# A change to a kernel

A Trainium2 kernel in raw Bass for eight cores. Each change is traced through the code before it is run; then its result is given, and at the end why.

## The inputs

From the reference program:

~~~python
D_MODEL = 1024
BATCH = 8
SEQ = 2048
DEPTH = 2
D_MIX = D_MODEL
DN_HEADS = 4
DN_DK = 128
DN_DV = 128
DN_CONV = 4
DN_CHUNK = 64
DN_WIDTH = DN_HEADS * DN_DV
DN_KEY_WIDTH = DN_HEADS * DN_DK
GLA_HEADS = 4
GLA_DK = 64
GLA_DV = 128
GLA_GATE_RANK = 16
GLA_TAU = 16.0
GLA_CHUNK = 16
GLA_WIDTH = GLA_HEADS * GLA_DV
GLA_KEY_WIDTH = GLA_HEADS * GLA_DK
IN_SIZES = (DN_KEY_WIDTH, DN_KEY_WIDTH, DN_WIDTH,
            DN_WIDTH,
            DN_HEADS, DN_HEADS,
            GLA_KEY_WIDTH, GLA_KEY_WIDTH, GLA_WIDTH,
            GLA_WIDTH,
            GLA_GATE_RANK)
D_IN_PROJ = 3 * 512 + 512 + 4 + 4 + 256 + 256 + 512 + 512 + 16
DEEPNORM_ALPHA = (2.0 * DEPTH) ** 0.25
DEEPNORM_BETA = (8.0 * DEPTH) ** -0.25
NORM_EPS = 1e-6
def setup_inputs(seed: int = 0) -> dict:
    key = jax.random.key(seed)
    ks = jax.random.split(key, 12)
    f32 = jnp.float32
    x = jax.random.normal(ks[0], (BATCH, SEQ, D_MODEL), f32)
    col_scale = jnp.concatenate([
        jnp.ones((2 * DN_KEY_WIDTH,), f32),
        jnp.full((DN_WIDTH,), DEEPNORM_BETA, f32),
        jnp.ones((DN_WIDTH + 2 * DN_HEADS + 2 * GLA_KEY_WIDTH,), f32),
        jnp.full((GLA_WIDTH,), DEEPNORM_BETA, f32),
        jnp.ones((GLA_WIDTH + GLA_GATE_RANK,), f32)])
    w_in = jax.random.normal(ks[1], (DEPTH, D_MODEL, D_IN_PROJ), f32) * (D_MODEL ** -0.5) * col_scale
    conv_w = jax.random.normal(ks[2], (DEPTH, DN_CONV, DN_KEY_WIDTH * 2 + DN_WIDTH), f32) * (DN_CONV ** -0.5)
    dn_a_log = jnp.log(jax.random.uniform(ks[3], (DEPTH, DN_HEADS), f32, 1.0, 16.0))
    dt = jnp.exp(jax.random.uniform(ks[4], (DEPTH, DN_HEADS), f32, math.log(1e-3), math.log(1e-1)))
    dn_dt_bias = dt + jnp.log(-jnp.expm1(-dt))
    gla_gate_w2 = jax.random.normal(ks[5], (DEPTH, GLA_GATE_RANK, GLA_KEY_WIDTH), f32) * (GLA_GATE_RANK ** -0.5)
    gla_gate_b = 0.1 * jax.random.normal(ks[6], (DEPTH, GLA_KEY_WIDTH), f32)
    dn_norm_g = 1.0 + 0.02 * jax.random.normal(ks[7], (DEPTH, DN_DV), f32)
    gla_norm_g = 1.0 + 0.02 * jax.random.normal(ks[8], (DEPTH, GLA_DV), f32)
    w_out = jax.random.normal(ks[9], (DEPTH, D_MIX, D_MODEL), f32) * (D_MIX ** -0.5) * DEEPNORM_BETA
    ln_g = 1.0 + 0.02 * jax.random.normal(ks[10], (DEPTH, D_MODEL), f32)
    ln_b = 0.02 * jax.random.normal(ks[11], (DEPTH, D_MODEL), f32)
    return {"x": x, "w_in": w_in, "conv_w": conv_w, "dn_a_log": dn_a_log,
            "dn_dt_bias": dn_dt_bias, "gla_gate_w2": gla_gate_w2, "gla_gate_b": gla_gate_b,
            "dn_norm_g": dn_norm_g, "gla_norm_g": gla_norm_g, "w_out": w_out,
            "ln_g": ln_g, "ln_b": ln_b}
~~~

## The kernel

This version passes the check below. Parts that the changes do not touch are left out, as marked.

~~~python
import contextlib
import numpy as np
import concourse.bass as bass
import concourse.mybir as mybir
from concourse.bass_utils import run_bass_kernel_spmd
F32 = mybir.dt.float32
F32R = mybir.dt.float32r
BF16 = mybir.dt.bfloat16
ALU = mybir.AluOpType
AF = mybir.ActivationFunctionType
T = 2048
D = 1024
KC = 8
DEPTH = 2
NCH = 16
NU = DEPTH * NCH
D_IN = 3608
ALPHA = (2.0 * DEPTH) ** 0.25
EPS = 1e-6
NEG = -30000.0
NSLAB = 9
NSLOT = 11
FIRST, LAST = -4, NU + 1
SEMS = (
    "consts_ready", "params_in", "w8_in", "w2_in", "w8_ready", "nA_exp", "nA_ready", "dtb_ready", "gb_ready", "gain_ready",
    "ln_in", "xa_in0", "xa_in1", "xa_in2", "xa_in3", "xr_in0", "xr_in1", "stored0", "stored1",
    "a0_filled", "a0_read", "a1_filled", "a1_read",
    "halo_set", "halo_kept", "dgw_ready",
    "sq_ready", "e8_ready", "sp_ready", "lnk_ready", "g_ready", "neglbr_ready", "cc_ready", "E_ready",
    "et_filled", "et_ready", "ets_ready", "o1_filled", "z_filled", "z_ready", "kk_filled", "qk_filled", "tr_filled",
    "kvp_ready", "u_ready", "x0_ready", "sq16_ready", "attn_ready", "S_filled", "o2_filled", "o1_scaled", "ot_ready", "S32_ready", "Sbf_ready",
    "ltr_filled", "l_ready", "lev_filled", "lu_ready", "x_ready", "t32_filled", "t32_ready", "x1t_ready", "x12a_filled", "x64_ready", "mt_filled", "mt_ready", "x12_filled", "tt_ready",
    "w_filled", "wT_ready",
    "ga_filled", "ga_ready", "ktr_filled", "ktok_ready", "kv_filled", "R_ready", "gS_ready", "go_filled",
    "ssqD_ready", "ssqG_ready", "vD_ready", "vG_ready", "rsD_ready", "rsG_ready", "ogD_ready", "ogG_ready",
    "oT_filled", "oTd_ready", "oT_ready",
    "bn_ready", "mv_ready", "ve_ready", "rstd_ready", "ln_centred", "ln_done",
    "lf_ready", "gcum_ready", "ep_ready", "en_ready", "elast_ready", "state_zero", "ones_ready", "ident_ready", "identbf_ready", "keep_ones",
)
SLAB_COLS = (512, 0, 1024, 2056, 2568, 1536, 3080)
K_, Q_, V_, GQK_, VG_, Z_, ZG_, WO0_, WO1_ = range(NSLAB)
def a_order(it):
    even = it % 2 == 0
    a1 = -2 <= it <= NU - 3
    a2 = 0 <= it < NU
    out = 1 <= it <= NU
    names = []
    def use(name, when):
        if when:
            names.append(name)
    use("SM", -1 <= it < NU - 1)
    use("PJ0", a1)
    use("VG", a2)
    use("BT", a2)
    use("CUM", -1 <= it < NU - 1)
    use("PJ1", a1)
    use("Z", a2)
    use("CV0", a1)
    use("PJ2", a1)
    use("CV1", a1)
    use("ZG", a2)
    use("PJ3", a1)
    use("CV2", a1 and even)
    use("OP0", out)
    use("CV3", a1 and even)
    use("OP1", out)
    use("GR", a1 and even)
    use("XT", it <= NU - 5)
    use("GT", a1 and even)
    return names
A_USE = {}
for _it in range(FIRST, LAST + 1):
    for _name in a_order(_it):
        A_USE[_name, _it] = len(A_USE)
def build(layers):
    nc = bass.Bass("TRN2", target_bir_lowering=False)
    def din(name, shape):
        return nc.dram_tensor(name, list(shape), F32, kind="ExternalInput").ap()
    x_d = din("x", [T, D])
    w_in_d = din("w_in", [DEPTH, D, D_IN])
    conv_d = din("conv_wt", [128, DEPTH, 12, 4])
    alog_d = din("dn_a_log", [DEPTH, 4])
    dtb_d = din("dn_dt_bias", [DEPTH, 4])
    w2_d = din("gla_gate_w2", [DEPTH, 16, 256])
    gb_d = din("gate_b_t", [128, DEPTH, 2])
    gain_d = din("norm_g_t", [128, 2, DEPTH])
    w_out_d = din("w_out", [DEPTH, D, D])
    lng_d = din("ln_g", [DEPTH, D])
    lnb_d = din("ln_b", [DEPTH, D])
    y_d = nc.dram_tensor("y", [T, D], F32, kind="ExternalOutput").ap()
    x1_d = nc.dram_tensor("x1", [T, D], F32, kind="Internal").ap()
    with contextlib.ExitStack() as st:
        def sb(name, shape, dt=F32):
            return st.enter_context(nc.sbuf_tensor(name, list(shape), dt))
        S = {name: st.enter_context(nc.semaphore(name)) for name in SEMS}
        w_in = [st.enter_context(nc.semaphore("w_in%d" % i)) for i in range(NSLOT)]
        w = sb("w", [128, NSLOT, KC, 512], BF16)
        w8 = sb("w8", [128, DEPTH, KC, 24], BF16)
        w2 = sb("w2", [16, DEPTH, 256], BF16)
        xT = sb("xT", [128, 3, KC, 256], BF16)
        xa = sb("xa", [128, 4, D], BF16)
        xr = sb("xr", [128, 2, D])
        raw = sb("raw", [128, 2, 2, 260], F32R)
# ... lines 104 to 114 left out
        ET = sb("ET", [128, 4, 128])
        V = [sb("V%d" % i, [128, 4, 96]) for i in range(2)]
        U = sb("U", [128, 4, 128])
        LL = sb("LL", [128, 4, 64])
        XF = sb("XF", [128, 4, 64])
        BO = sb("BO", [128, 4, 64])
# ... lines 121 to 124 left out
        TT = sb("TT", [128, 2, 4, 128], BF16)
# ... lines 126 to 147 left out
        ident_bf = sb("ident_bf", [128, 128], BF16)
# ... lines 149 to 173 left out
        E = sb("E", [128, 3, 16])
# ... lines 175 to 182 left out
        def ps(name):
            return st.enter_context(nc.psum_tensor(name, [128, 512], F32))
        A = [ps("A0"), ps("A1")]
        I = [ps("I0"), ps("I1")]
        P = ps("P")
        TB = ps("TB")
        RA = ps("RA")
        RO = ps("RO")
        def h4(ap):
            return ap.rearrange("p (h c) -> p h c", h=4)
        def h2(ap):
            return ap.rearrange("p (h c) -> p h c", h=2)
        lev_bank = I[0][:, 0:384].rearrange("p (h c) -> p h c", h=4)
        def col4(ap, width=128):
            return ap.unsqueeze(2).broadcast_to([128, 4, width])
        def layer(n):
            return n // NCH
        def chunk_sl(n):
            return slice((n % 2) * 128, (n % 2) * 128 + 128)
        def a_bank(name, it):
            return A[A_USE[name, it] % 2]
        def a_filled(name, it):
            k = A_USE[name, it]
            return S["a%d_filled" % (k % 2)], k // 2 + 1
        def a_read(name, it):
            k = A_USE[name, it]
            return S["a%d_read" % (k % 2)], k // 2 + 1
        def a_sem(name, it, what):
            return S["a%d_%s" % (A_USE[name, it] % 2, what)]
        def w_slab(l, s):
            return w[:, (NSLAB * l + s) % NSLOT]
        def w_loaded(l, s):
            i = NSLAB * l + s
            return w_in[i % NSLOT], 16 * (i // NSLOT + 1)
        def sp_prog(e):
            def params(out, in_):
                e.dma_start(out=out, in_=in_).then_inc(S["params_in"], 16)
            params(alog[:], alog_d.rearrange("l h -> (l h)").partition_broadcast(128))
            params(dtb[:], dtb_d.rearrange("l h -> (l h)").partition_broadcast(128))
            params(ngb[:], gb_d)
            params(gain[:], gain_d)
            params(convw[:], conv_d)
            e.wait_ge(*w_loaded(0, GQK_))
            for n in range(NU + 2):
                if n < NU:
                    c = n % NCH
                    src = x_d if layer(n) == 0 else x1_d
                    if n >= 2:
                        e.wait_ge(S["stored%d" % (n % 2)], 16 * (n // 2))
                    if layer(n):
                        e.wait_ge(S["stored%d" % (n % 2)], 16 * ((n - NCH) // 2 + 1))
                    e.dma_start(out=xr[:, n % 2, :], in_=src[c * 128:(c + 1) * 128, :]).then_inc(S["xr_in%d" % (n % 2)], 16)
                if n % NCH == 0 and n < NU:
                    l = layer(n)
                    if l:
                        e.wait_ge(S["ln_done"], NCH * l)
                    e.dma_start(out=lng[:], in_=lng_d[l].partition_broadcast(128)).then_inc(S["ln_in"], 16)
                    e.dma_start(out=lnb[:], in_=lnb_d[l].partition_broadcast(128)).then_inc(S["ln_in"], 16)
                o = n - 1
                if 0 <= o < NU:
                    dst = x1_d if layer(o) == 0 else y_d
                    c = o % NCH
                    e.wait_ge(S["ln_done"], o + 1)
                    e.dma_start(out=dst[c * 128:(c + 1) * 128, :], in_=xr[:, o % 2, :]).then_inc(S["stored%d" % (o % 2)], 16)
            e.wait_ge(S["stored0"], 16 * (NU // 2))
            e.wait_ge(S["stored1"], 16 * (NU // 2))
        def pool_prog(e):
            def tt(out, in0, in1, op):
                return e.tensor_tensor(out=out, in0=in0, in1=in1, op=op)
            def load_x(n):
                if not 0 <= n < NU:
                    return
                src = x_d if layer(n) == 0 else x1_d
                c = n % NCH
                if n >= 4:
                    e.wait_ge(*a_filled("XT", n - 8))
                if layer(n):
                    e.wait_ge(S["stored%d" % (c % 2)], 16 * (c // 2 + 1))
                e.dma_start(out=xa[:, n % 4, :], in_=src[c * 128:(c + 1) * 128, :]).then_inc(S["xa_in%d" % (n % 4)], 16)
            def load_w(l, s):
                if s < WO0_:
                    src = w_in_d[l].rearrange("(k p) c -> p k c", p=128)[:, :, SLAB_COLS[s]:SLAB_COLS[s] + 512]
                else:
                    src = w_out_d[l].rearrange("(k p) c -> p k c", p=128)[:, :, (s - WO0_) * 512:(s - WO0_ + 1) * 512]
                e.dma_start(out=w_slab(l, s), in_=src).then_inc(w_in[(NSLAB * l + s) % NSLOT], 16)
            def select(out, in_, base, cm, stp, cmp, fill, n=128):
                return e.affine_select(out=out, in_=in_, pattern=[[stp, n]], base=base, channel_multiplier=cm,
                                       compare_op=cmp, fill=fill)
            load_x(0)
            load_x(1)
            load_w(0, K_)
            def constants():
                e.memset(ET[:, 0, :], 0.0)
                e.memset(ET[:, 2, :], 1.0).then_inc(S["ones_ready"], 1)
                e.wait_ge(S["ones_ready"], 1)
                select(ident[:], ET[:, 2, :], 0, -1, 1, ALU.is_equal, 0.0)
                select(maskLE[:], ET[:, 2, :], 0, -1, 1, ALU.is_ge, 0.0)
                select(ET[:, 1, :], ET[:, 0, :], 0, -1, 1, ALU.is_ge, NEG).then_inc(S["ident_ready"], 1)
                e.wait_ge(S["ident_ready"], 1)
                e.tensor_copy(out=ident_bf[:], in_=ident[:]).then_inc(S["identbf_ready"], 1)
            def scaled_params():
                e.tensor_copy(out=dtb16[:, :, 4:8], in_=dtb[:]).then_inc(S["dtb_ready"], 1)
                e.tensor_scalar(out=ngb[:], in0=ngb[:], scalar1=-1.0, scalar2=None, op0=ALU.mult).then_inc(S["gb_ready"], 1)
                e.tensor_scalar(out=gain[:], in0=gain[:], scalar1=128.0 ** 0.5, scalar2=None,
                                op0=ALU.mult).then_inc(S["gain_ready"], 1)
                e.wait_ge(S["nA_exp"], 1)
                e.tensor_scalar(out=nA[:], in0=nA[:], scalar1=-1.0, scalar2=None, op0=ALU.mult).then_inc(S["nA_ready"], 1)
                e.wait_ge(S["w8_in"], 32 * DEPTH)
                e.tensor_scalar(out=w8[:, :, :, 0:4], in0=w8[:, :, :, 0:4], scalar1=-1.0, scalar2=None,
                                op0=ALU.mult).then_inc(S["w8_ready"], 1)
                e.wait_ge(S["nA_ready"], 1)
# ... lines 294 to 324 left out
            def unit(it, k):
                b = it // 2 + 1
                return 6 * b + (k if it % 2 == 0 else 4 + k)
            def conv_of(u):
                b, i = divmod(u, 6)
                return ("CV%d" % (i % 4), 2 * b - 2 + i // 4)
            def halo_in(it, k):
                u = unit(it, k)
                b, i = divmod(u, 6)
                if u >= 2:
                    e.wait_ge(*a_filled(*conv_of(u - 2)))
                if b % 8 == 0:
                    ins = e.tensor_copy(out=raw[:, u % 2, :, 1:4], in_=zero3[:])
                else:
                    e.wait_ge(S["halo_kept"], 6 * (b - 1) + i + 1)
                    ins = e.tensor_copy(out=raw[:, u % 2, :, 1:4], in_=halo[:, i])
                ins.then_inc(S["halo_set"], 1)
            def conv_weights(it, k):
                u = unit(it, k)
                b, i = divmod(u, 6)
                tile = (4, 0, 8)[i // 2] + 2 * (i % 2)
                if u >= 2:
                    e.wait_ge(*a_filled(*conv_of(u - 2)))
                cw = convw[:, b // 8, tile:tile + 2, :].rearrange("p a j -> p (a j)")
                tt(dgw[:, u % 2], ident[:].unsqueeze(1).broadcast_to([128, 8, 128]),
                   cw.unsqueeze(2).broadcast_to([128, 8, 128]), ALU.mult).then_inc(S["dgw_ready"], 1)
            def halo_out(it, k):
                u = unit(it, k)
                e.wait_ge(*a_read("PJ%d" % k, it))
                e.wait_ge(S["halo_set"], u + 1)
                e.tensor_copy(out=halo[:, u % 6], in_=raw[:, u % 2, :, 257:260]).then_inc(S["halo_kept"], 1)
            for it in range(FIRST, LAST + 1):
# ... lines 357 to 375 left out
                if it == 13:
                    e.wait_ge(*a_filled("PJ1", 12))
                    load_w(1, V_)
                    e.wait_ge(*a_filled("PJ3", 12))
                    load_w(1, GQK_)
                if it == 14:
                    e.wait_ge(*a_filled("PJ1", 13))
                    load_w(1, VG_)
                    e.wait_ge(*a_filled("PJ3", 13))
                    load_w(1, Z_)
                if has_p:
# ... lines 387 to 431 left out
                if it == 15:
                    e.wait_ge(*a_filled("VG", 15))
                    load_w(1, ZG_)
                    e.wait_ge(*a_filled("Z", 15))
                    load_w(1, WO0_)
                    e.wait_ge(*a_filled("ZG", 15))
                    load_w(1, WO1_)
                if -1 <= it <= NU - 3 and not even:
                    b = it // 2 + 1
                    e.wait_ge(S["ep_ready"], b + 1)
                    if b >= 3:
                        e.wait_ge(S["gS_ready"], 2 * b - 4)
                        e.wait_ge(S["R_ready"], 2 * b - 3)
                    src = gA[:].rearrange("p (a c t) -> p c a t", a=2, c=2)[:, :, :, 127]
                    e.tensor_copy(out=elast[:, b % 3], in_=src).then_inc(S["elast_ready"], 1)
                if 0 <= it + 2 < NU:
                    q = it + 2
                    e.wait_ge(*a_read("CV3", 2 * (q // 2) - 2))
                    if q:
                        e.wait_ge(*a_filled("SM", it))
                    kc = kT[:, (q // 2) % 2, :, chunk_sl(q)]
                    qc = qT[:, (q // 2) % 2, :, chunk_sl(q)]
                    tt(sqs[:, 0], kc, kc, ALU.mult)
                    tt(sqs[:, 1], qc, qc, ALU.mult).then_inc(S["sq_ready"], 1)
                if has_r:
                    e.wait_ge(S["mv_ready"], r + 1)
                    e.tensor_scalar(out=ve, in0=mv[:, 1:2], scalar1=EPS, scalar2=None, op0=ALU.add).then_inc(S["ve_ready"], 1)
                    e.wait_ge(S["ve_ready"], r + 1)
                    tt(rstd, ve, mhalf[:, 0:1], ALU.pow).then_inc(S["rstd_ready"], 1)
        def pe_prog(e):
            def mm(out, lhsT, rhs, start=True, stop=True):
                return e.matmul(out, lhsT=lhsT, rhs=rhs, start=start, stop=stop)
            def a_free(name, it):
                k = A_USE[name, it]
                if k >= 2:
                    e.wait_ge(S["a%d_read" % (k % 2)], k // 2)
            def pj(it, k, h0=0, h1=2):
                b = it // 2 + 1
                l = b // 8
                if it % 2 == 0:
                    s, c0 = (K_, Q_)[k // 2], (k % 2) * 256
                    if k == 0:
                        e.wait_ge(*a_read("XT", 2 * b - 3))
                else:
                    s, c0 = (V_, GQK_)[k // 2], (k % 2) * 256
                if h0 == 0:
                    if k % 2 == 0:
                        e.wait_ge(*w_loaded(l, s))
                    a_free("PJ%d" % k, it)
                bank = a_bank("PJ%d" % k, it)
                ws = w_slab(l, s)
                for hh in range(h0, h1):
                    for kc in range(KC):
                        ins = mm(bank[:, hh * 256:(hh + 1) * 256], ws[:, kc, c0 + hh * 128:c0 + (hh + 1) * 128],
                                 xT[:, b % 3, kc, :], start=(kc == 0), stop=(kc == KC - 1))
                if h1 == 2:
                    ins.then_inc(a_sem("PJ%d" % k, it, "filled"), 1)
            def conv(it, k):
                b = it // 2 + 1
                u = 6 * b + (k if it % 2 == 0 else 4 + k)
                name = "CV%d" % k
                e.wait_ge(S["dgw_ready"], u + 1)
                e.wait_ge(S["halo_set"], u + 1)
                e.wait_ge(*a_read("PJ%d" % k, it))
                a_free(name, it)
                bank = a_bank(name, it)
                for hh in range(2):
                    for j in range(4):
                        ins = mm(bank[:, hh * 256:(hh + 1) * 256], dgw[:, u % 2, hh * 4 + j, :],
                                 raw[:, u % 2, hh, 1 + j:257 + j], start=(j == 0), stop=(j == 3))
                ins.then_inc(a_sem(name, it, "filled"), 1)
            def token_major(name, it, s):
                n = it
                l = layer(n)
                e.wait_ge(*w_loaded(l, s))
                a_free(name, it)
                bank = a_bank(name, it)
                for kc in range(KC):
                    ins = mm(bank[:, :], xT[:, (n // 2) % 3, kc, chunk_sl(n)], w_slab(l, s)[:, kc, :],
                             start=(kc == 0), stop=(kc == KC - 1))
                ins.then_inc(a_sem(name, it, "filled"), 1)
            def out_proj(it, half, k0, k1):
                r = it - 1
                l = layer(r)
                name = "OP%d" % half
                bank = a_bank(name, it)
                if k0 == 0:
                    e.wait_ge(S["oTd_ready"], r + 1)
                    e.wait_ge(*w_loaded(l, WO0_ + half))
                    a_free(name, it)
                for kc in range(k0, k1):
                    if kc == 4:
                        e.wait_ge(S["oT_ready"], r + 1)
                    ins = mm(bank[:, :], oT[:, kc, :], w_slab(l, WO0_ + half)[:, kc, :],
                             start=(kc == 0), stop=(kc == KC - 1))
                if k1 == KC:
                    ins.then_inc(a_sem(name, it, "filled"), 1)
            def level(n, lev):
                src = V[(lev - 1) % 2]
                e.wait_ge(*((S["l_ready"], n + 1) if lev == 1 else (S["lu_ready"], 4 * n + lev - 1)))
                if lev == 2:
# ... lines 533 to 535 left out
                for h in range(4):
# ... lines 537 to 543 left out
                    if lev <= 4:
                        for lo in (0, 32, 64, 96):
# ... lines 546 to 548 left out
                            else:
                                ins = mm(lev_bank[p, h, 0:32], src[p, h, 32:64], src[p, h, 0:32])
                ins.then_inc(S["lev_filled"], 1)
            def join_32(n):
                e.wait_ge(S["x_ready"], 4 * n + 4)
                for h in range(4):
                    c = slice(h * 32, (h + 1) * 32)
                    for lo in (0, 64):
                        x1, x2 = slice(lo, lo + 32), slice(lo + 32, lo + 64)
                        mm(I[0][x1, c], LL[x2, h, 0:32], XF[x2, h, 32:64])
                        ins = mm(I[1][x1, c], XF[x1, h, 0:32], idc32[x1, :])
                ins.then_inc(S["t32_filled"], 1)
            def joined_32(n):
                e.wait_ge(S["t32_ready"], n + 1)
                e.wait_ge(S["x1t_ready"], n + 1)
                for h in range(4):
                    for lo in (0, 64):
                        x1 = slice(lo, lo + 32)
                        ins = mm(I[1][x1, 128 + h * 32:160 + h * 32], X1T[x1, h, :], T32[x1, h, :])
                ins.then_inc(S["x12a_filled"], 1)
            e.wait_ge(S["identbf_ready"], 1)
            for it in range(FIRST, LAST + 1):
                n, r, m = it, it - 1, it + 1
                has_p, has_r, has_m = 0 <= n < NU, 0 <= r < NU, 0 <= m < NU
                a1 = -2 <= it <= NU - 3
                even = it % 2 == 0
                if it == -1:
                    e.wait_ge(S["consts_ready"], 1)
                nb, ns = (n // 2) % 2, chunk_sl(n)
                rb, rsl = (r // 2) % 2, chunk_sl(r)
                last_r = r % NCH == NCH - 1
                if has_p:
                    e.wait_ge(S["g_ready"], n + 1)
                    if r >= 1:
                        e.wait_ge(S["R_ready"], r)
                    mm(P[:, :], ident_bf[:], negU[:].unsqueeze(1).broadcast_to([128, 4, 128]), start=True, stop=False)
                    for h in range(4):
                        ins = mm(P[:, h * 128:(h + 1) * 128], g4[:, h:h + 1].broadcast_to([128, 128]), maskLE[:],
                                 start=False, stop=(h == 3))
                    ins.then_inc(S["et_filled"], 1)
                if has_r:
                    if r:
                        e.wait_ge(S["Sbf_ready"], r)
                        e.wait_ge(S["ga_ready"], r)
                    e.wait_ge(S["wT_ready"], r + 1)
                    for h in range(4):
                        ins = mm(RO[:, h * 128:(h + 1) * 128], qT[:, rb, h, rsl], S_bf[:, h, :])
                    ins.then_inc(S["o1_filled"], 1)
                    for h in range(4):
                        c = slice(h * 128, (h + 1) * 128)
                        mm(RA[:, c], TT[:, r % 2, h, :], vp[:, r % 2, h, :], start=True, stop=False)
                        ins = mm(RA[:, c], wT[:, r % 2, h, :], S_bf[:, h, :], start=False, stop=True)
                    ins.then_inc(S["z_filled"], 1)
                if has_m:
                    b = m // 2
                    if it == -1:
                        e.wait_ge(S["w8_ready"], 1)
                    e.wait_ge(*a_read("XT", m - 4))
                    a_free("SM", it)
                    bank = a_bank("SM", it)
                    for kc in range(KC):
                        mm(bank[:, 0:8], xT[:, b % 3, kc, chunk_sl(m)], w8[:, layer(m), kc, 0:8],
                           start=(kc == 0), stop=(kc == KC - 1))
                    e.wait_ge(S["sq_ready"], m + 1)
                    for j in range(2):
                        for h in range(4):
                            ins = mm(bank[:, 8 + 4 * j + h:9 + 4 * j + h], sqs[:, j, h, :], ones_bf[:])
                    ins.then_inc(a_sem("SM", it, "filled"), 1)
                if has_p:
                    e.wait_ge(*a_read("CV3", 2 * (n // 2) - 2))
                    if n:
                        e.wait_ge(S["tt_ready"], n)
                    for h in range(4):
                        ins = mm(I[0][:, h * 128:(h + 1) * 128], kT[:, nb, h, ns], kT[:, nb, h, ns])
                    ins.then_inc(S["kk_filled"], 1)
                    for h in range(4):
                        ins = mm(I[1][:, h * 128:(h + 1) * 128], kT[:, nb, h, ns], qT[:, nb, h, ns])
                    ins.then_inc(S["qk_filled"], 1)
                    e.wait_ge(*a_read("CV1", 2 * (n // 2) - 1))
                    if r >= 1:
                        e.wait_ge(S["oT_ready"], r)
# ... lines 630 to 632 left out
                    for h in range(4):
                        e.transpose(tb[:, h * 128:(h + 1) * 128], kT[:, nb, h, ns], ident_bf[:])
                    for h in range(4):
                        ins = e.transpose(tb[:, 512 + h * 128:512 + (h + 1) * 128], vT[:, nb, h, ns], ident_bf[:])
                    ins.then_inc(S["tr_filled"], 1)
                if a1:
# ... lines 639 to 652 left out
                if has_p:
# ... lines 654 to 659 left out
                    ins.then_inc(S["ltr_filled"], 1)
                    a_free("BT", it)
                    bank = a_bank("BT", it)
                    for h in range(4):
                        ins = mm(bank[64:128, h * 64:(h + 1) * 64], U[0:64, h, 64:128], idc[0:64, :])
                    ins.then_inc(a_sem("BT", it, "filled"), 1)
                if has_m:
                    e.wait_ge(S["g_ready"], m + 1)
                    a_free("CUM", it)
                    bank = a_bank("CUM", it)
                    mm(bank[:, 0:4], maskLE[:], g4[:])
                    mm(bank[:, 4:8], ones_f[:].broadcast_to([128, 128]), g4[:]).then_inc(a_sem("CUM", it, "filled"), 1)
                if a1:
                    pj(it, 1)
# ... lines 674 to 703 left out
                if has_r:
# ... lines 705 to 707 left out
                    for h in range(4):
                        c = slice(h * 128, (h + 1) * 128)
                        mm(RO[:, c], qhz[:, rb, h, rsl], gS[:, h // 2, :], start=True, stop=False)
                        ins = mm(RO[:, c], ag[:, h, :], vG[:, r % 2, c], start=False, stop=True)
                    ins.then_inc(S["go_filled"], 1)
                if has_p:
# ... lines 714 to 720 left out
                if has_p:
                    level(n, 5)
                    token_major("ZG", it, ZG_)
                    join_32(n)
                if a1:
                    pj(it, 3, 0, 1)
                if has_r:
# ... lines 728 to 731 left out
                    for h in range(8):
                        ins = e.transpose(tb[:, h * 128:(h + 1) * 128], og[:, h, :], ident_bf[:])
                    ins.then_inc(S["oT_filled"], 1)
                if has_p:
# ... lines 736 to 740 left out
                if has_r:
                    out_proj(it, 0, 0, KC)
                if has_p:
                    e.wait_ge(S["x64_ready"], n + 1)
                    for h in range(4):
                        mm(I[0][0:64, h * 64:(h + 1) * 64], XF[0:64, h, :], idc[0:64, :])
                        ins = mm(I[1][0:64, h * 64:(h + 1) * 64], BO[64:128, h, :], XF[64:128, h, :])
                    ins.then_inc(S["mt_filled"], 1)
                if a1 and even:
                    conv(it, 3)
                if has_r:
                    out_proj(it, 1, 0, KC)
                if a1 and even:
                    b = it // 2 + 1
                    if it == -2:
                        e.wait_ge(S["w8_in"], 32 * DEPTH)
                    a_free("GR", it)
                    bank = a_bank("GR", it)
                    for kc in range(KC):
                        ins = mm(bank[0:16, 0:256], w8[:, b // 8, kc, 8:24], xT[:, b % 3, kc, :],
                                 start=(kc == 0), stop=(kc == KC - 1))
                    ins.then_inc(a_sem("GR", it, "filled"), 1)
                if has_p:
                    e.wait_ge(S["mt_ready"], n + 1)
                    for h in range(4):
                        ins = mm(I[0][0:64, 256 + h * 64:256 + (h + 1) * 64], T1s[:, h, :], Ms[:, h, :])
                    ins.then_inc(S["x12_filled"], 1)
                if it <= NU - 5:
                    x4 = it + 4
                    e.wait_ge(S["xa_in%d" % (x4 % 4)], 16 * (x4 // 4 + 1))
                    a_free("XT", it)
                    bank = a_bank("XT", it)[:].bitcast(BF16)
                    for kc in range(KC):
                        ins = e.transpose(bank[:, kc * 128:(kc + 1) * 128], xa[:, x4 % 4, kc * 128:(kc + 1) * 128], ident_bf[:])
                    ins.then_inc(a_sem("XT", it, "filled"), 1)
                if a1 and even:
                    b = it // 2 + 1
                    if it == -2:
                        e.wait_ge(S["w2_in"], 16 * DEPTH)
                    e.wait_ge(*a_read("GR", it))
                    a_free("GT", it)
                    bank = a_bank("GT", it)
                    for pr in range(2):
                        ins = mm(bank[:, pr * 256:(pr + 1) * 256], w2[:, b // 8, pr * 128:(pr + 1) * 128], grT[:])
                    ins.then_inc(a_sem("GT", it, "filled"), 1)
                if has_p:
                    e.wait_ge(S["tt_ready"], n + 1)
                    e.wait_ge(S["kvp_ready"], n + 1)
                    if has_r:
                        e.wait_ge(S["ogG_ready"], r + 1)
                    for h in range(4):
                        ins = mm(RO[:, h * 128:(h + 1) * 128], kG[:, h, :], TT[:, n % 2, h, :])
                    ins.then_inc(S["w_filled"], 1)
        def act_prog(e):
            def act(out, in_, func, **kw):
                return e.activation(out=out, in_=in_, func=func, **kw)
            def evac(name, it, out, in_, func, **kw):
                e.wait_ge(*a_filled(name, it))
                return act(out, in_, func, **kw).then_inc(a_sem(name, it, "read"), 1)
            def raw_evac(it, k):
                u = 6 * (it // 2 + 1) + (k if it % 2 == 0 else 4 + k)
                if u >= 2:
                    e.wait_ge(S["halo_kept"], u - 1)
                evac("PJ%d" % k, it, raw[:, u % 2, :, 4:260], h2(a_bank("PJ%d" % k, it)[:, :]), AF.Copy)
            def silu(it, k):
                b = it // 2 + 1
                dst = ((kT, qT)[k // 2] if it % 2 == 0 else vT)
                evac("CV%d" % k, it, dst[:, b % 2, 2 * (k % 2):2 * (k % 2) + 2, :], h2(a_bank("CV%d" % k, it)[:, :]), AF.Silu)
            def lu(n, lev):
                e.wait_ge(S["lev_filled"], 5 * n + lev)
                c1 = 64 if lev < 4 else 32
                e.copy(out=V[lev % 2][:, :, 0:c1], in_=lev_bank[:, :, 0:c1]).then_inc(S["lu_ready"], 1)
            def table(func):
                act(warm, ones_f[:], func)
            for it in range(FIRST, LAST + 1):
                n, r, m = it, it - 1, it + 1
                has_p, has_r, has_m = 0 <= n < NU, 0 <= r < NU, 0 <= m < NU
                a1 = -2 <= it <= NU - 3
                even = it % 2 == 0
                if it == -1:
# ... lines 821 to 825 left out
                if gates:
                    e.wait_ge(*a_filled("GT", it - 1))
                    if b == 0:
                        e.wait_ge(S["gb_ready"], 1)
# ... lines 830 to 832 left out
                    for pr in range(2):
                        ins = act(gA[:, pr * 256:(pr + 1) * 256], bank[:, pr * 256:(pr + 1) * 256], AF.Exp, scale=-1.0,
                                  bias=ngb[:, b // 8, pr:pr + 1])
                    ins.then_inc(a_sem("GT", it - 1, "read"), 1)
                if has_p:
                    e.wait_ge(S["et_filled"], n + 1)
# ... lines 839 to 847 left out
                if has_m:
                    e.wait_ge(*a_read("SM", it))
                    act(e8[:], sm16[:, 0:8], AF.Exp).then_inc(S["e8_ready"], 1)
                    e.wait_ge(S["e8_ready"], m + 1)
                    act(sp8[:], e8[:], AF.Ln, bias=1.0).then_inc(S["sp_ready"], 1)
                    act(lnk[:], sm16[:, 8:12], AF.Ln).then_inc(S["lnk_ready"], 1)
                if gates:
                    e.wait_ge(*a_read("GT", it - 1))
                    act(gA[:], gA[:], AF.Ln, bias=1.0).then_inc(S["lf_ready"], 1)
                if a1:
# ... lines 858 to 863 left out
                if has_m:
                    e.wait_ge(S["lnk_ready"], m + 1)
                    act(E[:, m % 3, 12:16], lnk[:], AF.Exp, scale=0.5)
                    e.wait_ge(*a_read("CUM", it))
                    act(E[:, m % 3, 0:12], ein[:], AF.Exp).then_inc(S["E_ready"], 1)
                if gates:
# ... lines 870 to 878 left out
                if has_p:
                    table(AF.Silu)
                    evac("Z", it, zD[:, n % 2], h4(a_bank("Z", it)[:, :]), AF.Silu)
                if has_r:
                    e.wait_ge(S["ot_ready"], r + 1)
# ... lines 884 to 903 left out
                if has_p:
                    evac("ZG", it, zG[:, n % 2], h4(a_bank("ZG", it)[:, :]), AF.Silu)
                    e.wait_ge(S["t32_filled"], n + 1)
                    e.copy(out=T32, in_=h4(I[0][:, 0:128])).then_inc(S["t32_ready"], 1)
                if has_r:
# ... lines 909 to 912 left out
                    tb = TB[:].bitcast(BF16).rearrange("p (h c) -> p h c", h=8)
                    act(oT[:, 0:4, :], tb[:, 0:4, :], AF.Copy, scale=gain[:, 0, l:l + 1]).then_inc(S["oTd_ready"], 1)
                    act(oT[:, 4:8, :], tb[:, 4:8, :], AF.Copy, scale=gain[:, 1, l:l + 1]).then_inc(S["oT_ready"], 1)
                if has_p:
                    e.wait_ge(S["x12a_filled"], n + 1)
                    act(XF[0:32, :, 32:64], h4(I[1][0:32, 128:256]), AF.Copy, scale=-1.0)
                    act(XF[64:96, :, 32:64], h4(I[1][64:96, 128:256]), AF.Copy, scale=-1.0).then_inc(S["x64_ready"], 1)
                if a1 and even:
                    silu(it, 2)
                if has_p:
                    e.wait_ge(S["x64_ready"], n + 1)
                    for lo in (0, 64):
                        e.copy(out=TT[lo:lo + 64, n % 2, :, lo:lo + 64], in_=XF[lo:lo + 64])
                    e.wait_ge(S["mt_filled"], n + 1)
                    e.copy(out=T1s, in_=h4(I[0][0:64, 0:256]))
                    e.copy(out=Ms, in_=h4(I[1][0:64, 0:256])).then_inc(S["mt_ready"], 1)
                if a1 and even:
                    silu(it, 3)
                if a1 and even:
                    evac("GR", it, grT[:], a_bank("GR", it)[0:16, 0:256], AF.Copy)
                if has_p:
                    e.wait_ge(S["x12_filled"], n + 1)
                    act(TT[0:64, n % 2, :, 64:128], h4(I[0][0:64, 256:512]), AF.Copy, scale=-1.0).then_inc(S["tt_ready"], 1)
                if it <= NU - 5:
                    x4 = it + 4
                    src = a_bank("XT", it)[:].bitcast(BF16).rearrange("p (k c) -> p k c", k=KC)
                    evac("XT", it, xT[:, (x4 // 2) % 3, :, chunk_sl(x4)], src, AF.Copy)
                if has_p:
                    e.wait_ge(S["w_filled"], n + 1)
                    act(wT[:, n % 2], h4(RO[:, :]), AF.Copy, scale=-1.0).then_inc(S["wT_ready"], 1)
                    table(AF.Exp)
        def dve_prog(e):
            def tt(out, in0, in1, op):
                return e.tensor_tensor(out=out, in0=in0, in1=in1, op=op)
            def stt(out, in0, sc, in1, op0, op1):
                return e.scalar_tensor_tensor(out=out, in0=in0, scalar=sc, in1=in1, op0=op0, op1=op1)
            def raw_evac(it, k):
                u = 6 * (it // 2 + 1) + (k if it % 2 == 0 else 4 + k)
                name = "PJ%d" % k
                e.wait_ge(*a_filled(name, it))
                if u >= 2:
                    e.wait_ge(S["halo_kept"], u - 1)
                e.tensor_copy(out=raw[:, u % 2, :, 4:260], in_=h2(a_bank(name, it)[:, :])).then_inc(a_sem(name, it, "read"), 1)
            def x_add(n, lev):
                if lev < 5:
                    e.wait_ge(S["lu_ready"], 4 * n + lev)
                    tt(V[lev % 2][:, :, 64:96], V[(lev - 1) % 2][:, :, 64:96], lev_bank[:, :, 64:96],
                       ALU.add).then_inc(S["x_ready"], 1)
                else:
                    e.wait_ge(S["lev_filled"], 5 * n + 5)
                    for lo in (0, 32, 64, 96):
                        p = slice(lo, lo + 32)
                        ins = tt(XF[p, :, lo % 64:lo % 64 + 32], V[0][p, :, 64:96], lev_bank[p, :, 64:96], ALU.add)
                    ins.then_inc(S["x_ready"], 1)
            def norm_centre(r):
                z = xr[:, r % 2, :]
                e.wait_ge(S["mv_ready"], r + 1)
                e.wait_ge(S["ln_in"], 32 * (layer(r) + 1))
                stt(z, z, mv[:, 0:1], lng[:], ALU.subtract, ALU.mult).then_inc(S["ln_centred"], 1)
            def norm_scale(r):
                z = xr[:, r % 2, :]
                e.wait_ge(S["rstd_ready"], r + 1)
                e.wait_ge(S["ln_centred"], r + 1)
                stt(z, z, rstd, lnb[:], ALU.mult, ALU.add).then_inc(S["ln_done"], 1)
# ... lines 977 to 979 left out
            for it in range(FIRST, LAST + 1):
                n, r, m = it, it - 1, it + 1
                has_p, has_r, has_m = 0 <= n < NU, 0 <= r < NU, 0 <= m < NU
                a1 = -2 <= it <= NU - 3
                even = it % 2 == 0
                last_r = r % NCH == NCH - 1
# ... lines 986 to 990 left out
                if has_m:
                    e.wait_ge(*a_filled("SM", it))
                    tt(sm16[:], a_bank("SM", it)[:, 0:16], dtb16[:, layer(m), :], ALU.add).then_inc(a_sem("SM", it, "read"), 1)
                if has_p:
                    e.wait_ge(S["kk_filled"], n + 1)
# ... lines 996 to 1037 left out
                if has_m:
                    e.wait_ge(*a_filled("CUM", it))
                    e.wait_ge(S["neglbr_ready"], m + 1)
                    bank = a_bank("CUM", it)
                    stt(cc[:], bank[:, 0:4], -1.0, neglbr[:], ALU.mult, ALU.subtract).then_inc(S["cc_ready"], 1)
                    e.tensor_copy(out=ein[:, 0:8], in_=bank[:, 0:8])
                    e.wait_ge(S["cc_ready"], m + 1)
                    tt(ein[:, 8:12], bank[:, 4:8], cc[:], ALU.add).then_inc(a_sem("CUM", it, "read"), 1)
                if gates:
                    e.wait_ge(S["lf_ready"], b + 1)
# ... lines 1048 to 1080 left out
                if gates:
                    e.wait_ge(S["ep_ready"], b + 1)
                    e.wait_ge(*a_filled("PJ2", it))
                    bank = a_bank("PJ2", it)
                    for i in range(2):
                        p = slice(64 * i, 64 * i + 64)
                        out = qhz[p, b % 2].rearrange("p (a i) t -> p i a t", i=2)[:, i]
                        ins = stt(out, h2(bank[p, :]), 0.125, h2(gA[p, :]), ALU.mult, ALU.mult)
                    ins.then_inc(a_sem("PJ2", it, "read"), 1)
                if has_p:
                    x_add(n, 4)
# ... lines 1092 to 1104 left out
                if a1:
                    if even:
                        raw_evac(it, 3)
                    else:
                        e.wait_ge(S["en_ready"], b + 1)
                        e.wait_ge(*a_filled("PJ3", it))
                        tt(kh[:, b % 2], h2(a_bank("PJ3", it)[:, :]), h2(gB[:, :]), ALU.mult).then_inc(a_sem("PJ3", it, "read"), 1)
                if has_r:
                    e.wait_ge(S["xr_in%d" % (r % 2)], 16 * (r // 2 + 1))
                for half in range(2):
                    if has_r:
                        name = "OP%d" % half
                        z = xr[:, r % 2, half * 512:(half + 1) * 512]
                        e.wait_ge(*a_filled(name, it))
                        stt(z, z, ALPHA, a_bank(name, it)[:, :], ALU.mult, ALU.add).then_inc(a_sem(name, it, "read"), 1)
                    if has_r:
                        e.wait_ge(*a_read(name, it))
                        e.bn_stats(out=bn[:, half, :], in_=z).then_inc(S["bn_ready"], 1)
                if has_r:
# ... lines 1124 to 1132 left out
_CACHE = {}
# ... lines 1134 to 1148 left out
def kernel(**inputs):
    in_maps = [_prep_inputs(inputs, b) for b in range(8)]
    if "nc" not in _CACHE:
        _CACHE["nc"] = build(list(range(DEPTH)))
    res = run_bass_kernel_spmd(_CACHE["nc"], in_maps, core_ids=list(range(8)))
    return np.stack([np.asarray(r["y"]) for r in res.results], axis=0).astype(np.float32)
~~~

## The check

Each version is built for the chip and then run in the instruction-level simulator with its race detector on. The run must end, and the outputs must be finite and agree with the reference within bounds. A version can fail by a data race, a semaphore race, a deadlock, NaN or inf, wrong values, a read of memory that it has not written, or a refusal by the build. The simulator fills memory that was never written with NaN and refuses most reads of bytes that still belong to an earlier tile.

## Change 1, to the kernel above

~~~diff
--- before.py
+++ after.py
@@ -23,7 +23,7 @@
 FIRST, LAST = -4, NU + 1
 SEMS = (
     "consts_ready", "params_in", "w8_in", "w2_in", "w8_ready", "nA_exp", "nA_ready", "dtb_ready", "gb_ready", "gain_ready",
-    "ln_in", "xa_in0", "xa_in1", "xa_in2", "xa_in3", "xr_in0", "xr_in1", "stored0", "stored1",
+    "ln_in", "xa_in0", "xa_in1", "xa_in2", "xa_in3", "xT_in0", "xT_in1", "xr_in0", "xr_in1", "stored0", "stored1",
     "a0_filled", "a0_read", "a1_filled", "a1_read",
     "halo_set", "halo_kept", "dgw_ready",
     "sq_ready", "e8_ready", "sp_ready", "lnk_ready", "g_ready", "neglbr_ready", "cc_ready", "E_ready",
@@ -65,7 +65,6 @@
     use("CV3", a1 and even)
     use("OP1", out)
     use("GR", a1 and even)
-    use("XT", it <= NU - 5)
     use("GT", a1 and even)
     return names
 A_USE = {}
@@ -209,6 +208,8 @@
             return S["a%d_read" % (k % 2)], k // 2 + 1
         def a_sem(name, it, what):
             return S["a%d_%s" % (A_USE[name, it] % 2, what)]
+        def x_turned(x):
+            return S["xT_in%d" % (x % 2)], 16 * KC * (x // 2 + 1)
         def w_slab(l, s):
             return w[:, (NSLAB * l + s) % NSLOT]
         def w_loaded(l, s):
@@ -223,7 +224,21 @@
             params(gain[:], gain_d)
             params(convw[:], conv_d)
             e.wait_ge(*w_loaded(0, GQK_))
+            def x_transposes(x):
+                if x >= NU:
+                    return
+                if x >= 2:
+                    e.wait_ge(*x_turned(x - 2))
+                if x >= 6:
+                    e.wait_ge(*a_filled("ZG", x - 6))
+                e.wait_ge(S["xa_in%d" % (x % 4)], 16 * (x // 4 + 1))
+                for kc in range(KC):
+                    e.dma_start(out=xT[:, (x // 2) % 3, kc, chunk_sl(x)], in_=xa[:, x % 4, kc * 128:(kc + 1) * 128],
+                                transpose=True).then_inc(S["xT_in%d" % (x % 2)], 16)
+            for x in range(5):
+                x_transposes(x)
             for n in range(NU + 2):
+                x_transposes(n + 5)
                 if n < NU:
                     c = n % NCH
                     src = x_d if layer(n) == 0 else x1_d
@@ -255,7 +270,7 @@
                 src = x_d if layer(n) == 0 else x1_d
                 c = n % NCH
                 if n >= 4:
-                    e.wait_ge(*a_filled("XT", n - 8))
+                    e.wait_ge(*x_turned(n - 4))
                 if layer(n):
                     e.wait_ge(S["stored%d" % (c % 2)], 16 * (c // 2 + 1))
                 e.dma_start(out=xa[:, n % 4, :], in_=src[c * 128:(c + 1) * 128, :]).then_inc(S["xa_in%d" % (n % 4)], 16)
@@ -471,7 +486,8 @@
                 if it % 2 == 0:
                     s, c0 = (K_, Q_)[k // 2], (k % 2) * 256
                     if k == 0:
-                        e.wait_ge(*a_read("XT", 2 * b - 3))
+                        e.wait_ge(*x_turned(2 * b))
+                        e.wait_ge(*x_turned(2 * b + 1))
                 else:
                     s, c0 = (V_, GQK_)[k // 2], (k % 2) * 256
                 if h0 == 0:
@@ -603,7 +619,7 @@
                     b = m // 2
                     if it == -1:
                         e.wait_ge(S["w8_ready"], 1)
-                    e.wait_ge(*a_read("XT", m - 4))
+                    e.wait_ge(*x_turned(m))
                     a_free("SM", it)
                     bank = a_bank("SM", it)
                     for kc in range(KC):
@@ -765,14 +781,6 @@
                     for h in range(4):
                         ins = mm(I[0][0:64, 256 + h * 64:256 + (h + 1) * 64], T1s[:, h, :], Ms[:, h, :])
                     ins.then_inc(S["x12_filled"], 1)
-                if it <= NU - 5:
-                    x4 = it + 4
-                    e.wait_ge(S["xa_in%d" % (x4 % 4)], 16 * (x4 // 4 + 1))
-                    a_free("XT", it)
-                    bank = a_bank("XT", it)[:].bitcast(BF16)
-                    for kc in range(KC):
-                        ins = e.transpose(bank[:, kc * 128:(kc + 1) * 128], xa[:, x4 % 4, kc * 128:(kc + 1) * 128], ident_bf[:])
-                    ins.then_inc(a_sem("XT", it, "filled"), 1)
                 if a1 and even:
                     b = it // 2 + 1
                     if it == -2:
@@ -933,10 +941,6 @@
                 if has_p:
                     e.wait_ge(S["x12_filled"], n + 1)
                     act(TT[0:64, n % 2, :, 64:128], h4(I[0][0:64, 256:512]), AF.Copy, scale=-1.0).then_inc(S["tt_ready"], 1)
-                if it <= NU - 5:
-                    x4 = it + 4
-                    src = a_bank("XT", it)[:].bitcast(BF16).rearrange("p (k c) -> p k c", k=KC)
-                    evac("XT", it, xT[:, (x4 // 2) % 3, :, chunk_sl(x4)], src, AF.Copy)
                 if has_p:
                     e.wait_ge(S["w_filled"], n + 1)
                     act(wT[:, n % 2], h4(RO[:, :]), AF.Copy, scale=-1.0).then_inc(S["wT_ready"], 1)
~~~

### Trace

1. The diff, in order.
 - SEMS gains `xT_in0` and `xT_in1`.
 - `a_order` loses `"XT"`, so every later `A_USE` index shifts, and with it bank parity and the `a0_*`/`a1_*` counts.
 - `x_turned(x)` returns `xT_in(x%2)` with value 128*(x//2+1).
 - SP gains `x_transposes`: eight transposing DMAs per chunk from `xa` slot x%4 into `xT` slot (x//2)%3, five chunks before the loop and chunk n+5 in trip n.
 - Pool's `load_x` waits on `x_turned(n - 4)` instead of the XT fill.
 - PE's `pj` and SM waits move to `x_turned`.
 - PE's XT transposes and ACT's XT evacuation go.

2. Operands of the new DMA. `xa` is BF16 [128,4,1024] and the source is 128x128. The destination `xT[:, slot, kc, chunk_sl(x)]` is also 128 partitions by 128 columns, BF16. Byte offsets inside a partition are multiples of 256. The Trainium skill's DMA page asks for HWDGE, a 2-byte dtype, a partition count that is a multiple of 16, an SBUF destination and 32-byte alignment; SP issue meets all five. An SBUF source also has backing there, since that page speaks of SBUF→SBUF transposes. out[d,t] = xa[t, kc*128+d] is what the PE transpose plus copy wrote, and BF16 data is moved without rounding.

3. Could two transposing streams overlap? That page warns of silent corruption between different streams. The only printed `transpose=True` is on SP; Pool's DMAs are plain or casting loads. One stream, so the warning is not triggered.

4. Semaphore counts. Each chunk adds 8*16 = 128. x=0: `xT_in0` reaches 128, and `x_turned(0)` is 128. x=2: SP first waits for `x_turned(0)`, then adds to 256. x=17: waits for `x_turned(15)`, `xT_in1` = 1024, then ends at 128*9 = 1152. x=31: 2048. The skill warns that partial counts of several DMAs on one semaphore can mix. Here every wait is at a full multiple of 128, and the next eight are issued only after the previous eight have all counted, so no mixed count can meet a wait.

5. Is `xa` safe? The transposes wait for `xa_in(x%4)` at 16*(x//4+1): x=4 waits for 32 on `xa_in0`. Refilling slot 0 with chunk 4 waits for `x_turned(0)`, completion of all eight reads of chunk 0. Load 31 waits for `x_turned(27)` = 128*14 on `xT_in1`. Both directions are closed by completion counts.

6. Could a transpose overwrite an `xT` half still in use? Chunk x lands on chunk x-6 (three blocks). For x=6 the old data is chunk 0, read by PJ0..PJ3 at it=-2 and -1, GR at -2, SM at -1, and VG, Z, ZG at it=0. The wait is `a_filled("ZG", 0)`. PE issues ZG last among these, since the second half of PJ3 at odd it=-1 precedes it=0, and the skill says matmuls finish in program order. For x=7, chunk 1 is read by SM at it=0 and ZG at it=1; the wait is ZG at 1. For x=31 it is ZG at 25. Block readers of that half are already past. This closes the write-after-read.

7. Is data present before PE reads? `pj` at it=-2, k=0 waits for `x_turned(0)` and `x_turned(1)`. At it=28, b=15, it waits for chunks 30 and 31. Odd-trip PJ, GR and the token-major products follow on the same PE queue. SM for m waits for `x_turned(m)` itself. First reads are covered.

8. The A banks after the shift. Even trip: CV3, OP1, GR, GT. GT now waits for OP1's read, where XT waited for it before. In the next trip SM waits for GR's read, already demanded by GT's `a_read("GR", it)`, and PJ0 waits for GT's read as before. ACT takes that in `gates` near the top of its trip, ahead of work needing PJ0. Odd trip: OP1, then SM and PJ0 of the next. SM waits for OP0's read and PJ0 for OP1's read, both done by DVE in the earlier trip without later PE work. The PE order of the remaining names still matches `a_order`, and all bank choices go through the helpers. Fills on one bank remain serialised by `a_free`, so ACT and DVE increments of one read semaphore stay ordered.

9. Can SP block itself in the loop? Trip n issues x=n+5, waiting for ZG(n-1), then loads `xr` n, then stores o=n-1 after `ln_done` n. At n=1: ZG(0) needs trip 0, whose chunks were turned earlier; `xr` 1 is wanted at it=2. At n=11: x=16 needs layer-1 chunk 0, stored in SP trip 1. At n=26: x=31 needs `x1` chunk 15, stored in trip 16. PJ0 at it=12 needs chunk 15, issued in trip 10, which waits only for ZG(9). The tail returns when x>=32. No cycle shows here.

10. Prologue. SP waits for `w_loaded(0, GQK_)` before the first transpose. Pool's `load_x(4)` now waits for `x_turned(0)`. Question: does Pool issue `load_x(4)` before `load_w(0, GQK_)`? If so, each waits on the other. The old wait, XT at it=-4, did not involve GQK. The printed head has only `load_x(0)`, `load_x(1)`, `load_w(0, K_)`; the deciding Pool lines are left out. Nothing printed shows that order, so this stays open without becoming a finding.

11. Waits lost with the removed blocks: PE's `xa_in` and `a_free`, ACT's XT-filled. The first moves to SP. For ACT, `grT` is still guarded by the wait on GT filled in the following trip, and `kT`/`qT` overwrites by waits on CV filled. PE's I0 and RO reuse keep `tt_ready` and `ogG_ready`.

12. Weighing. The riskiest new access is the transpose into `xT` over chunk x-6, closed by the wait for ZG(x-6) with PE's in-order completion. The printed lines hold no race, miscount or illegal operand. The residual risk is a startup cycle through the GQK weight wait, ahead of a builder limit on SBUF-sourced transposes. The forecast is a pass.

Verdict before the run: it passes the check (chance of passing: 69 in 100).

### Result

The version passed the check. It also gave the right result on a Trainium2 chip.

## Why change 1 passed

A near version failed with a semaphore race:

~~~text
SemaphoreRace: SP (I-23430) increments semaphore 115:xT_in0 from 128 to 144 and is not ordered after Pool (I-21501)'s wait for it >= 128, which can be met by SP (I-23412) (incremented it to 16), SP (I-23413) (incremented it to 32), SP (I-23414) (incremented it to 48), SP (I-23415) (incremented it to 64), SP (I-23416) (incremented it to 80), SP (I-23417) (incremented it to 96), SP (I-23418) (incremented it to 112), SP (I-23419) (incremented it to 128) and also by SP (I-23413) (incremented it to 32), SP (I-23414) (incremented it to 48), SP (I-23415) (incremented it to 64), SP (I-23416) (incremented it to 80), SP (I-23417) (incremented it to 96), SP (I-23418) (incremented it to 112), SP (I-2341 [cut]
~~~

From that version to this one:

~~~diff
--- before.py
+++ after.py
@@ -228,4 +228,6 @@
                 if x >= NU:
                     return
+                if x >= 2:
+                    e.wait_ge(*x_turned(x - 2))
                 if x >= 6:
                     e.wait_ge(*a_filled("ZG", x - 6))
~~~

Eight transposing DMAs per chunk count on one of only two semaphores, `xT_in0` and `xT_in1`, so chunks x and x+2 share one. `x_turned(x)` waits for 128*(x//2+1). That value proves chunk x landed only if no DMA of chunk x+2 can contribute to it.

The line that ensures this is `e.wait_ge(*x_turned(x - 2))` ahead of the eight `dma_start` calls. All eight completions of chunk x-2 have counted before any of chunk x is issued.

The near version differs only by lacking that wait under `if x >= 2:`. Its message says so. SP I-23412 to I-23419, likely chunk 0, raise `xT_in0` to 128. Pool's wait for 128, likely `load_x(4)` with `e.wait_ge(*x_turned(n - 4))`, could also be met by a set that starts at I-23413. The unordered increment I-23430, 128 to 144, is likely chunk 2's first DMA.

The deciding rule comes from the message: a wait must be met by one set of increments only. The Trainium skill's DMA page gives the physical reason: two DMAs in flight on one semaphore can fill the count before the earlier one has landed. Pool could then refill `xa` under an unfinished read, and PE could read a stale `xT`.

The trace in hindsight. The forecast was right. Step 4 decided it: it names the wait on `x_turned(0)` before chunk 2 and notes that only full multiples of 128 are waited for. Its counts recompute: 128, 256, 1024 to 1152 for chunk 17, and 2048 for chunk 31.

One clause is too strong: step 9 says chunk 15's transposes in trip 10 wait "only for ZG(9)". The code also makes them wait for `x_turned(13)` and for `xa_in3`, and SP reaches trip 10 only after its wait for `ln_done` 9 in trip 9. All of these can be met before PJ0 at it=12, so the step's conclusion stands. 

The result settles step 10's doubt: the startup wait on `w_loaded(0, GQK_)` closes no cycle with `load_x(4)`, though the deciding Pool lines are left out. It also settles step 12's doubt about a transpose sourced from SBUF: it built, and the chip gave the right result. Step 3's single stream and step 8's match between PE order and `a_order` rested partly on left-out lines.

To carry over. When several DMAs per item share a semaphore with later items and waits ask for the count of each item rather than only the total, check that each batch is issued only after a wait for the full count of the earlier batch on that semaphore.
